# A change to a kernel

A Trainium2 kernel in Tile for eight cores. Each change is traced through the code before it is run; then its result is given, and at the end why.

## The inputs

From the reference program:

~~~python
D_MODEL = 1024
BATCH = 1
SEQ = 256
DEPTH = 2
HEAD_DIM = 64
D_MIX = D_MODEL
DN_HEADS = 6
DN_WIDTH = DN_HEADS * HEAD_DIM
FX_HEADS = 6
FX_WIDTH = FX_HEADS * HEAD_DIM
POOL_GROUPS = 4
POOL_WIDTH = D_MIX - DN_WIDTH - FX_WIDTH
POOL_GROUP_DIM = POOL_WIDTH // POOL_GROUPS
POOL_WINDOWS = (2, 4, 8, 16)
CONV_WIDTH = 4
DN_CHUNK = 64
FX_BLOCK = 128
D_FF = 2816
N_EXPERTS = 8
TOP_K = 2
D_FF_EXPERT = 1536
N_DENSE = (DEPTH + 1) // 2
N_MOE = DEPTH // 2
EPS = 1e-6
N_IN = 4 * DN_WIDTH + 2 * DN_HEADS + 3 * FX_WIDTH + FX_HEADS + POOL_WIDTH
kernel_name = 'hybrid_deltanet_fox_pool_moe'
F32 = jnp.float32
_drawn_inputs = setup_float32
def setup_float32(seed: int = 0) -> dict:
    key = jax.random.key(0)
    ks = list(jax.random.split(key, 32))
    counter = [0]
    def nk():
        counter[0] += 1
        return ks[counter[0] - 1]
    def nrm(shape, scale):
        return scale * jax.random.normal(nk(), shape, F32)
    def gain(shape):
        return 1.0 + nrm(shape, 0.05)
    L = DEPTH
    x = nrm((BATCH, SEQ, D_MODEL), 1.0)
    norm1 = gain((L, D_MODEL))
    w_in = nrm((L, D_MODEL, N_IN), D_MODEL ** -0.5)
    dn_conv = nrm((L, CONV_WIDTH, 3 * DN_WIDTH), CONV_WIDTH ** -0.5)
    dn_a_log = jnp.log(jax.random.uniform(nk(), (L, DN_HEADS), F32, 1.0, 16.0))
    dt0 = jnp.exp(jax.random.uniform(nk(), (L, DN_HEADS), F32, math.log(1e-3), math.log(1e-1)))
    dn_dt_bias = dt0 + jnp.log(-jnp.expm1(-dt0))
    dn_onorm = gain((L, HEAD_DIM))
    fx_qnorm = gain((L, HEAD_DIM))
    fx_knorm = gain((L, HEAD_DIM))
    fx_f_bias = 2.0 + nrm((L, FX_HEADS), 0.5)
    pool_w = nrm((L, POOL_GROUPS, POOL_GROUP_DIM, POOL_GROUP_DIM), POOL_GROUP_DIM ** -0.5)
    pool_scale = 1.0 + nrm((L, POOL_WIDTH), 0.1)
    w_out = nrm((L, D_MIX, D_MODEL), 0.5 * D_MIX ** -0.5)
    norm2 = gain((L, D_MODEL))
    ffn_gate = nrm((N_DENSE, D_MODEL, D_FF), D_MODEL ** -0.5)
    ffn_up = nrm((N_DENSE, D_MODEL, D_FF), D_MODEL ** -0.5)
    ffn_down = nrm((N_DENSE, D_FF, D_MODEL), 0.5 * D_FF ** -0.5)
    router = nrm((N_MOE, D_MODEL, N_EXPERTS), D_MODEL ** -0.5)
    moe_gate = nrm((N_MOE, N_EXPERTS, D_MODEL, D_FF_EXPERT), D_MODEL ** -0.5)
    moe_up = nrm((N_MOE, N_EXPERTS, D_MODEL, D_FF_EXPERT), D_MODEL ** -0.5)
    moe_down = nrm((N_MOE, N_EXPERTS, D_FF_EXPERT, D_MODEL), 0.5 * D_FF_EXPERT ** -0.5)
    return {'x': x, 'norm1': norm1, 'w_in': w_in, 'dn_conv': dn_conv, 'dn_a_log': dn_a_log,
            'dn_dt_bias': dn_dt_bias, 'dn_onorm': dn_onorm, 'fx_qnorm': fx_qnorm, 'fx_knorm': fx_knorm,
            'fx_f_bias': fx_f_bias, 'pool_w': pool_w, 'pool_scale': pool_scale, 'w_out': w_out,
            'norm2': norm2, 'ffn_gate': ffn_gate, 'ffn_up': ffn_up, 'ffn_down': ffn_down,
            'router': router, 'moe_gate': moe_gate, 'moe_up': moe_up, 'moe_down': moe_down}
def setup_float32(seed=0):
    import zlib
    import numpy as np
    out = dict(_drawn_inputs(seed))
    spreads = {}
    factors = {'fx_qnorm': 3.781, 'fx_knorm': 3.669}
    for name, (base, spread) in spreads.items():
        noise = np.random.default_rng([zlib.crc32(name.encode()), seed]).standard_normal(out[name].shape)
        drawn = base * np.exp(spread * noise) if base else spread * noise
        out[name] = __import__('jax').numpy.asarray(drawn.astype(out[name].dtype))
    for name, factor in factors.items():
        out[name] = (out[name] * factor).astype(out[name].dtype)
    return out
def setup_inputs():
    return {k: jnp.asarray(v).astype(jnp.bfloat16) for k, v in setup_float32(0).items()}
~~~

## The kernel

This version passes the check below. Parts that the changes do not touch are left out, as marked.

~~~python
import contextlib
import concourse.bass as bass
from concourse import mybir
F32 = mybir.dt.float32
BF = mybir.dt.bfloat16
I32 = mybir.dt.int32
AF = mybir.ActivationFunctionType
OP = mybir.AluOpType
AX = mybir.AxisListType
ET = mybir.EngineType
GROUPS = [list(range(8))]
AX8 = ("core_a", "core_b", "hbm")
EPS = 1e-6
NEG = -1.0e30
CLAMP = 40.0
LNEXP = "natural_log_exp_and_others"
def input_shard_spec():
    return {
        "w_out": (None, None, AX8),
        "ffn_gate": (None, None, AX8),
        "ffn_up": (None, None, AX8),
        "ffn_down": (None, AX8, None),
        "router": (None, AX8, None),
        "moe_gate": (None, AX8, None, None),
        "moe_up": (None, AX8, None, None),
        "moe_down": (None, AX8, None, None),
    }
def kernel(tc, ins, outs):
    nc = tc.nc
    with (
        tc.sbuf_pool(name="const", bufs=1) as cp,
        tc.sbuf_pool(name="work", bufs=1) as wp,
        tc.psum_pool(name="psum", bufs=2) as pp,
        nc.allow_low_precision("bf16 operands with fp32 accumulation"),
    ):
        with tc.manual_schedule(engines={ET.PE, ET.Activation, ET.DVE, ET.Pool}):
            _body(tc, nc, ins, outs[0], cp, wp, pp)
def _body(tc, nc, ins, out, cp, wp, pp):
    V, A, G, PE, SP = nc.vector, nc.scalar, nc.gpsimd, nc.tensor, nc.sync
    mm = PE.matmul
    def ct(shape, dt, name):
        return cp.tile(shape, dt, name=name)
    def wt(shape, dt, name, bufs=1):
        return wp.tile(shape, dt, name=name, tag=name, bufs=bufs)
    def ps(tag, shape, dt=F32):
        return pp.tile(shape, dt, name="ps_" + tag, tag=tag, bufs=1 if tag in ("c0", "c1") else 2)
    def rng(v, lo, hi):
        return nc.s_assert_within(v, lo, hi, skip_runtime_bounds_check_because="function of the core index in range(8)")
    def off(eng):
        pid = eng.partition_id()
        is6 = rng(eng.snap((pid * 43) >> 8), 0, 1)
        is7 = rng(eng.snap((pid + 1) >> 3), 0, 1)
        h = rng(eng.snap(pid - is6 - is7), 0, 5)
        return pid, is6, is7, h
    def spin(n, rhs=None, tag="pj"):
        w = 512 if rhs is None else 256
        p = ps(tag, [128, 512])
        for i in range(n):
            mm(p[:, 0:w], lhsT=warm[:, 0:128], rhs=warm[:] if rhs is None else rhs,
               start=True, stop=True)
    D = slice(0, 64)
    H = slice(64, 128)
# ... lines 63 to 68 left out
    xtok = cp.tile([128, 2, 1024], BF, name="xtok", tag="ag", bufs=3)
# ... lines 70 to 73 left out
    for l in range(2):
        W3.append(cp.tile([128, 8, 3, 128], BF, name=f"W3_{l}", tag=f"W3_{l}"))
# ... lines 76 to 78 left out
    def load_wab(l, e):
        e.dma_start(out=wab[:, l, :, 0:12], in_=wv[l][:, :, 1536:1548])
        e.dma_start(out=wab[:, l, :, 12:18], in_=wv[l][:, :, 2700:2706])
# ... lines 82 to 85 left out
    def load_pb3():
      for j, nm in enumerate(("dn_dt_bias", "dn_a_log", "fx_f_bias")):
        SP.dma_start(out=pb3[64:70, j, :], in_=ins[nm].rearrange("l h -> (l h)").unsqueeze(0).to_broadcast([6, 12]))
    pid, is6, is7, h = off(SP)
    def load_w3(l, b):
        if b == 0:
            o1 = h * 64 + is6 * (2706 - 320) + is7 * 128
            o2 = h * 64 + 1548 + is6 * (2770 - 1868) + is7 * 128
        else:
            o1 = h * 64 + 384 * b
            o2 = h * 64 + 1548 + 384 * b
        SP.dma_start(out=W3[l][:, :, b, 0:64], in_=wv[l][:, :, bass.ds(rng(SP.snap(o1), 0, 2898), 64)])
        SP.dma_start(out=W3[l][:, :, b, 64:128], in_=wv[l][:, :, bass.ds(rng(SP.snap(o2), 0, 2898), 64)])
    def load_w4(l):
        SP.dma_start(out=W4[l][:, :, 0:64], in_=wv[l][:, :, bass.ds(h * 64 + 1152, 64)])
# ... lines 101 to 113 left out
    SP.dma_start(out=stag[10:12, :], in_=ins["norm2"][:, bass.ds(pid * 128, 128)])
    pw0 = ct([128, 2, 64], BF, "pw0")
    SP.dma_start(out=pw0[:], in_=ins["pool_w"][:, bass.ds(is7 * 2, 2)].rearrange("l g c d -> (g c) l d"))
    Wrb = ct([128, 8], BF, "Wrb")
    SP.dma_start(out=Wrb[:], in_=ins["router"][0])
    Wo = [ct([128, 8, (128, 144)[l]], BF, f"Wo{l}") for l in range(2)]
    def load_wo(l):
        wo = ins["w_out"][l]
        SP.dma_start(out=Wo[l][0:64, 0:6, 0:128], in_=wo[0:384, :].rearrange("(k p) c -> p k c", p=64))
        SP.dma_start(out=Wo[l][64:128, 0:6, 0:128], in_=wo[384:768, :].rearrange("(k p) c -> p k c", p=64))
        SP.dma_start(out=Wo[l][:, 6:8, 0:128], in_=wo[768:1024, :].rearrange("(k p) c -> p k c", p=128))
# ... lines 125 to 137 left out
    gB = ct([128, 128], BF, "gB")
    SP.dma_start(out=gB[:], in_=ins["norm2"][1:2, bass.ds(pid * 128, 128)].to_broadcast([128, 128]))
    Mg = ct([128, 8, 1536], BF, "Mg")
    Mu = ct([128, 8, 1536], BF, "Mu")
# ... lines 142 to 145 left out
    def load_moe(k):
        SP.dma_start(out=Mg[:, k:k + 2, :], in_=mg[:, k:k + 2, :])
        SP.dma_start(out=Mu[:, k:k + 2, :], in_=mu[:, k:k + 2, :])
    def load_moe_mid():
        V.memset(Mg[0:1, 2:6:2, 0:1], 0.0)
        V.memset(Mu[0:1, 2:6:2, 0:1], 0.0)
        load_moe(2)
        load_moe(4)
    def load_moe_rest():
        V.memset(Mg[0:1, 0:8:6, 0:1], 0.0)
        V.memset(Mu[0:1, 0:8:6, 0:1], 0.0)
        V.memset(Md[0:1, 0:8:4, 0:1], 0.0)
        for k in (0, 6):
            load_moe(k)
        for k in (0, 4):
            SP.dma_start(out=Md[:, k:k + 4, :], in_=md[:, k:k + 4, :])
    def load_moe_last():
        V.memset(Md[0:1, 8, 0:1], 0.0)
        SP.dma_start(out=Md[:, 8:12, :], in_=md[:, 8:12, :])
# ... lines 165 to 171 left out
    R = slice(64, 70)
# ... lines 173 to 176 left out
    G.affine_select(out=e6[R, :], in_=e6[R, :], pattern=[[-1, 6]], compare_op=OP.is_equal,
                    fill=0.0, base=0, channel_multiplier=1)
    keep = ct([70, 256], BF, "keep")
    G.memset(keep[R, :], 1.0)
    TLF = ct([128, 128], F32, "TLF")
# ... lines 182 to 205 left out
    G.memset(bd[64:128, 64:128], 1.0 / 64)
    pwb = ct([128, 2, 128], BF, "pwb")
    U = ct([128, 2, 128], BF, "U")
    Vf = ct([128, 2, 128], BF, "Vf")
    for t in (pwb, U, Vf):
        G.memset(t[:], 0.0)
    G.memset(xrow[:], 0.0)
    ones16 = ct([128, 16], BF, "ones16")
    G.memset(ones16[:], 1.0)
    io_pf = ct([128, 1], F32, "io_pf")
    V.tensor_copy(io_pf[:], io_p[:])
    ident = ct([128, 128], BF, "ident")
    V.tensor_scalar(ident[:], io_i[:], io_pf[:], None, OP.is_equal)
    identf = ct([128, 128], F32, "identf")
    V.tensor_scalar(identf[:], io_i[:], io_pf[:], None, OP.is_equal)
    jb = ct([128, 8], I32, "jb")
    jf = ct([128, 8], F32, "jf")
    for i, sh in enumerate((1, 4)):
        V.tensor_scalar(jb[:, i:i + 1], io_p[:], sh, None, OP.arith_shift_right)
    V.tensor_copy(jf[:, 0:2], jb[:, 0:2])
    def rsqrt(o, i, scale=1.0, post=-0.5):
        A.activation(o, i, AF.Ln, bias=epst[0:o.shape[0], :], scale=scale)
        A.activation(o, o, AF.Exp, scale=post)
    xT0 = cp.tile([128, 8, 256], BF, name="xT0", tag="ag", bufs=3)
    lmask = ct([128, 3, 128], BF, "lmask")
    def block_masks():
        for i, b in enumerate((2, 16)):
            vi = wt([128, 128], F32, "vi", 2)
            G.iota(vi[:], pattern=[[1, 128 // b], [0, b]], base=0, channel_multiplier=0,
                   allow_small_or_imprecise_dtypes=True)
            G.tensor_scalar(lmask[:, 2 - 2 * i, :], vi[:], jf[:, i:i + 1], None, OP.is_equal)
    gT = ct([128, 8], F32, "gT")
    pg0 = ps("pj", [128, 8], BF)
    PE.transpose(pg0[:], stg0[:], ident[0:8, 0:8])
    V.tensor_copy(gT[:], pg0[:])
    junk = cp.tile([128, 8, 128], BF, name="junk", tag="agh", bufs=4)
    ss0 = ct([128, 2], F32, "ss0")
    for b in range(2):
        A.activation(junk[:].rearrange("p a b -> p (a b)"), xtok[:, b, :], AF.Square, accum_out=ss0[:, b:b + 1])
    rsqrt(ss0[:], ss0[:], 1.0 / 1024)
    stgA = ct([24, 64], BF, "stgA")
    for q, tag in enumerate(("c0", "c1", "fx", "pj")):
        if q == 2:
            V.tensor_copy(stgA[:], stga[:, bass.ds(hv * 64, 64)])
        px = ps(tag, [128, 2, 256], BF)
        for b in range(2):
            for k in range(2):
                PE.transpose(px[:, k, 128 * b:128 * b + 128],
                             xtok[:, b, (2 * q + k) * 128:(2 * q + k + 1) * 128], ident[:])
        for k in range(2):
            kk = 2 * q + k
            if kk not in (5, 7):
                V.tensor_scalar(xT0[:, kk, :], px[:, k, :], gT[:, kk:kk + 1], None, OP.mult)
            else:
                A.activation(xT0[:, kk, :], px[:, k, :], AF.Copy, scale=gT[:, kk:kk + 1])
    def w4_cols(l):
        for j, (c0, s0) in enumerate(((hv, 0), (hv + 6, 1), (hv + 12, 2))):
            V.tensor_copy(W4[l][:, :, 64 + s0:70:3], wab[:, l, :, bass.ds(c0, 1)].to_broadcast([128, 8, 2]))
    cdiag = ct([64, 24, 128], BF, "cdiag")
    G.memset(cdiag[:, 0:8, 64:128], 0.0)
    G.memset(cdiag[:, 16:24, 0:64], 0.0)
    sA_ = ct([64, 24], F32, "sA_")
    def conv_cols():
        p = ps("sx", [64, 24], BF)
        PE.transpose(p[:], stgA[:], ident[0:24, 0:24])
        return p
    def conv_diags(l):
        for b in (1, 0, 2):
            conv_diag(l, b)
    def conv_diag(l, b):
        r = b * 8 + l * 4
        t = l * 12 + b
        c0 = 64 if b == 2 else 0
        G.tensor_tensor(cdiag[:, r:r + 4, c0:c0 + 64], ident[0:64, 0:64].unsqueeze(1).to_broadcast([64, 4, 64]),
                        sA_[:, t:t + 10:3].unsqueeze(2).to_broadcast([64, 4, 64]), OP.mult)
    pcc = conv_cols()
    spin(2)
    dg = wt([128, 2, 128], F32, "dg")
    for b in range(2):
        V.tensor_scalar(dg[:, b, :], identf[:], ss0[:, b:b + 1], 16.0 * 1024, OP.mult, OP.mult)
    V.tensor_copy(sA_[:], pcc[:])
    conv_diag(0, 1)
    w4_cols(0)
    def ecol(i):
        return e6[R, i:i + 1]
    rc_ = ct([70, 18], F32, "rc_")
    def rcol(i):
        return rc_[R, i:i + 1]
    V.tensor_tensor(rcol(0), ecol(0), ecol(3), OP.add)
    V.tensor_tensor(rcol(1), ecol(1), ecol(4), OP.add)
    V.tensor_scalar(rcol(2), rcol(0), 2.0, -1.0, OP.mult, OP.add)
    V.tensor_scalar(rcol(3), rcol(1), -1.0, 1.0, OP.mult, OP.add)
    V.scalar_tensor_tensor(rcol(10), ecol(2), -1.0, ecol(5), OP.mult, OP.subtract)
    V.tensor_scalar(rcol(8), ecol(0), -1.0, None, OP.mult)
    V.tensor_copy(rcol(9), ecol(3))
    V.tensor_tensor(rcol(15), ecol(3), ecol(4), OP.add)
    V.tensor_scalar(bcol[R, :], ecol(4), -1.0, None, OP.mult)
    fb = ct([70, 1], F32, "fb")
    V.tensor_tensor(fb[R, :], ecol(5), ecol(4), OP.subtract)
    mP = ct([128, 128], BF, "mP")
    mF = ct([128, 128], BF, "mF")
    sel = ct([128, 5], F32, "sel")
    hsel = sel[:, 0:1]
    psel = ct([128, 1], F32, "psel")
    nhsel = ct([128, 1], F32, "nhsel")
    def scan_consts():
        V.tensor_scalar(mP[:], io_i[:], io_pf[:], NEG, OP.is_lt, OP.mult)
        V.tensor_scalar(keep[R, :], keep[R, :], rcol(3), None, OP.mult)
    def sel_consts():
        V.tensor_copy(sel[:], tab[:, :, bass.ds(pidv, 1)].rearrange("p a o -> p (a o)"))
        V.tensor_scalar(psel[:], hsel, -1.0, 1.0, OP.mult, OP.add)
        V.tensor_scalar(nhsel[:], hsel, -0.5, None, OP.mult)
    def attn_consts():
        V.tensor_scalar(mF[:], io_i[:], io_pf[:], NEG, OP.is_gt, OP.mult)
    def more_consts():
        V.tensor_scalar(TLF[R, :], TLF[R, :], ecol(5), None, OP.mult)
    pr0 = ps("fx", [128, 256])
    for b in range(2):
        mm(pr0[:, 128 * b:128 * b + 128], lhsT=onesr[:], rhs=dg[:, b, :], start=True, stop=True)
    r0 = wt([128, 256], F32, "r")
    A.copy(r0[:], pr0[:])
    def first_r():
        return r0
    win = sel[:, 4:5]
    ic16 = ct([128, 16], F32, "ic16")
    pt6 = ct([70, 6], F32, "pt6")
    ea = ct([70, 2], F32, "ea")
    def head_params():
        V.tensor_copy(pt6[R, :], pb3[R, :, :].rearrange("p j (l h) -> p (j l) h", l=2)[:, :, bass.ds(hv, 1)].rearrange("p a o -> p (a o)"))
        V.tensor_scalar(rc_[R, 4:6], pt6[R, 0:2], rcol(0), None, OP.mult)
        V.scalar_tensor_tensor(rc_[R, 4:6], pt6[R, 4:6], rcol(10), rc_[R, 4:6], OP.mult, OP.add)
        A.activation(ea[R, :], pt6[R, 2:4], AF.Exp)
    def counts():
        V.tensor_scalar(ic16[:], io_i[:, 0:16], 1.0, win, OP.add, OP.min)
        V.reciprocal(ic16[:], ic16[:])
    def rscales(l):
        G.tensor_scalar(rcol(11 + l), ea[R, l:l + 1], ecol(0), -1.0, OP.mult, OP.mult)
        G.tensor_scalar(rcol(6 + l), ea[R, l:l + 1], ecol(3), -1.0, OP.mult, OP.mult)
        G.tensor_tensor(rcol(6 + l), rcol(6 + l), fb[R, :], OP.add)
        G.tensor_tensor(rcol(16 + l), rcol(6 + l), rcol(15), OP.mult)
    def masks():
        G.tensor_tensor(lmask[:, 1, :], lmask[:, 0, :], lmask[:, 2, :], OP.subtract)
        same16 = wt([128, 128], BF, "same16")
        upper = wt([128, 128], BF, "upper")
        G.tensor_copy(same16[:], lmask[:, 0, :])
        G.tensor_tensor(lmask[:, 0, :], ident[:], lmask[:, 2, :], OP.subtract)
        G.tensor_scalar(upper[:], io_i[:], io_pf[:], None, OP.is_gt)
        G.tensor_tensor(lmask[:, 0, :], lmask[:, 0, :], upper[:], OP.mult)
        G.tensor_scalar(lmask[:, 2, :], same16[:], -1.0, 1.0, OP.mult, OP.add)
    sT = ct([128, 12], F32, "sT")
    pls_ = ct([128, 2], F32, "pls_")
    scol = ct([128, 2], F32, "scol")
    onq = ct([64, 2], F32, "onq")
    res0 = ct([128, 256], F32, "res0")
    def late_params():
        p = ps("sx", [128, 12], BF)
        PE.transpose(p[:], stag[0:12, :], ident[0:12, 0:12])
        A.copy(sT[:], p[:])
        G.tensor_scalar(sT[:, 0:2], sT[:, 0:2], 0.125, None, OP.mult)
        G.tensor_scalar(onq[:], sT[0:64, 4:6], hsel[0:64, :], None, OP.mult)
        G.tensor_scalar(pls_[:], sT[:, 6:8], psel[:], None, OP.mult)
        G.tensor_scalar(scol[:], pls_[:], hsel, None, OP.add)
        for part, c0 in ((D, 0), (H, 64)):
            G.tensor_tensor(pwb[part, :, c0:c0 + 64], pw0[part], psel[part, :].unsqueeze(2).to_broadcast([64, 2, 64]),
                            OP.mult)
    def residual():
        pidp = PE.partition_id()
        pr = ps("c0", [128, 256])
        for b in range(2):
            mm(pr[:, b * 128:(b + 1) * 128], lhsT=xtok[:, b, bass.ds(pidp * 128, 128)], rhs=ident[:],
               start=True, stop=True)
        A.copy(res0[:], pr[:])
    io1 = ct([128, 128], F32, "io1")
    tri = ct([128, 128], BF, "tri")
    onesb = ct([128, 128], BF, "onesb")
    RI = ct([128, 144], F32, "RI")
    Wr = RI[:, 128:136]
    Wr2 = ct([128, 16], BF, "Wr2")
    WoT = ct([128, 8, 128], BF, "WoT")
    Mr = ct([128, 8, 8], F32, "Mr")
    def moe_consts():
        rscales(1)
        G.tensor_scalar(io1[:], io_i[:], 1.0, None, OP.add)
        G.tensor_scalar(tri[:], io_i[:], io_pf[:], None, OP.is_ge)
        G.memset(onesb[:], 1.0)
        G.memset(RI[:, 136:144], 0.0)
        G.tensor_copy(RI[:, 0:128], identf[:])
        G.tensor_tensor(Wr, Wrb[:], sT[:, 11:12].to_broadcast([128, 8]), OP.mult)
        G.tensor_copy(Wr2[:, 0:8], Wr)
        G.tensor_tensor(Wr2[:, 8:16], Wr, Wr2[:, 0:8], OP.subtract)
    def transpose_wo():
        for q in range(2):
            p = ps("pj", [128, 4, 128], BF)
            for k in range(4):
                PE.transpose(p[:, k, :], Wo[1][:, 4 * q + k, 0:128], ident[:])
            (A.copy if q else V.tensor_copy)(WoT[:, 4 * q:4 * q + 4, :], p[:])
    def router_image():
        p = ps("sx", [128, 8, 16])
        for k in range(8):
            mm(p[:, k, :], lhsT=WoT[:, k, :], rhs=Wr2[:], start=True, stop=True)
        V.tensor_reduce(Mr[:], p[:].rearrange("p k (a e) -> p k e a", a=2), AX.X, OP.add)
        V.tensor_copy(Wo[1][:, :, 128:136], Mr[:])
        V.tensor_tensor(Wo[1][:, :, 136:144], Mr[:], Wo[1][:, :, 128:136], OP.subtract)
    def exchange(sends, name):
        with multi([d for d, *_ in sends]) as send:
            for d, src, kind, pat in sends:
                send(d, src, kind, pat)
    @contextlib.contextmanager
    def multi(dsts):
        with tc.collective(replica_groups=GROUPS, shared_outs=[d[:] for d in dsts], sems=len(dsts)) as cc:
            sems, pend = list(cc.sems), []
            def send(d, src, kind, pat):
                sem = sems.pop(0)
                inc = cc.remote_dma_broadcast_einops(d[:], src, remote_sem=sem, **{kind: pat})
                pend.append((sem, inc, d))
            def wait():
                for sem, inc, d in pend:
                    cc.wait_inc(sem, inc, acquire=[d[:]])
                pend.clear()
            send.wait = wait
            yield send
            wait()
    def agtile(name):
        return cp.tile([128, 8, 256], BF, name=name, tag="ag", bufs=3)
    def allgather(src, name):
        dst = agtile(name)
        exchange([(dst, src, "repeat", "R p f -> S p R f")], name)
        return dst
    th = [slice(0, 128), slice(128, 256)]
    def times_g(res, gcol):
        rg = wt([128, 256], F32, "rg")
        V.tensor_scalar(rg[:], res[:], gcol, None, OP.mult)
        return rg
    def share_x(parts_, res, rg, gcol, rname, name, side=None):
        xs = wt([128, 256], BF, "xs")
        nres = ct([128, 256], F32, rname)
        sq = wt([128, 256], BF, "sqs")
        p = ps("fx", [16, 256])
        for b in range(2):
            q = parts_(b)
            V.scalar_tensor_tensor(xs[:, th[b]], q[:], gcol, rg[:, th[b]], OP.mult, OP.add)
            V.tensor_tensor(nres[:, th[b]], q[:], res[:, th[b]], OP.add)
            A.activation(sq[:, th[b]], nres[:, th[b]], AF.Square)
        mm(p[:], lhsT=ones16[:], rhs=sq[:], start=True, stop=True)
        ssr = wt([16, 256], BF, "ssr")
        V.tensor_copy(ssr[:], p[:])
        if side:
            side()
        spin(2 if side else 3)
        spin(8, xs[:])
        dst = agtile(name)
        ssa = wt([128, 256], BF, "ssa")
        exchange([(dst, xs[:], "repeat", "R p f -> S p R f"),
                  (ssa, ssr[:], "repeat", "R p f -> S (R p) f")], name)
        return nres, dst, ssa
    def row_rms(ssa):
        p = ps("fx", [128, 256])
        mm(p[:], lhsT=onesh[:], rhs=ssa[:], start=True, stop=True)
        r = wt([128, 256], F32, "r")
        rsqrt(r[:], p[:])
        return r
    JB = ((0, 256, 0), (256, 128, 128))
    def mixer(l, xT, rfun, side=None):
        pad = wt([128, 3, 260], BF, "pad")
        G.memset(pad[:, :, 0:4], 0.0)
        t4 = wt([70, 256], F32, "t4")
        rx = wt([70, 257], F32, "rx")
        G.memset(rx[R, 256:257], 0.0)
        if l == 0:
            block_masks()
        sz = wt([64, 256], F32, "sz")
        gz = wt([64, 256], F32, "gz")
        qk = wt([128, 2, 256], BF, "qk")
        vT = wt([128, 256], BF, "vT")
        val = wt([70, 256], F32, "val")
        XR, XL, XLb = (xrow[:, i, :] for i in range(3))
        pj = {}
        def proj(b, tag):
            pj[b] = ps(tag, [128, 256])
            for k in range(8):
                mm(pj[b][:], lhsT=W3[l][:, k, b, :], rhs=xT[:, k, :], start=(k == 0), stop=(k == 7))
        def scaled(b):
            V.tensor_tensor(pad[:, b, 4:260], pj[b][:], r[:], OP.mult)
        pc = {}
        skra = wt([70, 256], F32, "sk")
        sk, ra = skra[D, :], skra
        sq = wt([128, 256], F32, "sq")
        def conv(b, tag):
            m = 64 if b == 1 else 128
            pc[b] = pc[0] if b == 2 else ps(tag, [m, 256])
            for tau in range(4):
                mm(pc[b][:], lhsT=cdiag[:, b * 8 + l * 4 + tau, 0:m], rhs=pad[D, b, 1 + tau:257 + tau],
                   start=(tau == 0 and b < 2), stop=(tau == 3 and b > 0))
        def sig(t, i, src=None):
            A.activation(t, t if src is None else src, AF.Ln if i == 1 else AF.Exp, **(
                dict(bias=1.0) if i == 1 else dict(scale=-1.0)))
        def clamped(t, b):
            V.tensor_scalar(t, pc[b][:], -CLAMP, None, OP.max)
        if l:
            load_moe_rest()
        pj[1] = ps("pj", [128, 256])
        for k in range(8):
            if l and k == 2:
                r = rfun()
            mm(pj[1][:], lhsT=W3[l][:, k, 1, :], rhs=xT[:, k, :], start=(k == 0), stop=(k == 7))
        if l == 0:
            r = rfun()
        if l == 0:
            head_params()
        scaled(1)
        G.tensor_copy(qk[H, 1, :], pad[H, 1, 4:260])
        if l == 0:
            conv_diag(0, 0)
            rscales(0)
            conv_diag(0, 2)
            scan_consts()
        p4 = ps("pj", [70, 256])
        for k in range(8):
            mm(p4[:], lhsT=W4[l][:, k, :], rhs=xT[:, k, :], start=(k == 0), stop=(k == 7))
        V.tensor_tensor(t4[:], p4[:], r[0:70, :], OP.mult)
        conv(1, "fx")
        if l == 0:
            sel_consts()
        A.activation(ra[R, :], t4[R, :], AF.Abs, scale=rcol(2), bias=rcol(4 + l))
        clamped(sk, 1)
        V.tensor_scalar(rx[R, 0:256], t4[R, :], rcol(2), rcol(4 + l), OP.mult, OP.add)
        sig(skra[:], 0)
        sig(skra[:], 1)
        sig(sk, 2)
        proj(0, "c0")
        if l == 0:
            masks()
        if l == 0:
            attn_consts()
        scaled(0)
        V.scalar_tensor_tensor(rx[R, 0:256], rx[R, 0:256], 0.0, ra[R, :], OP.max, OP.add)
        proj(2, "c1")
        conv(0, "sx")
        if l == 0:
            late_params()
        sqk = wt([128, 2, 256], BF, "sqk")
        rn = wt([128, 2, 256], F32, "rn")
        qn = wt([128, 2, 256], BF, "qn")
        V.tensor_tensor(qk[D, 1, :], sk, pc[1][:], OP.mult)
        V.tensor_tensor(sqk[:, 1, :], qk[:, 1, :], qk[:, 1, :], OP.mult)
        V.tensor_tensor_scan(val[R, :], keep[R, :], rx[R, 0:256], 0.0, OP.mult, OP.add)
        pn1 = ps("pj", [128, 256])
        mm(pn1[:], lhsT=bd[:], rhs=sqk[:, 1, :], start=True, stop=True)
        spin(2, tag="c0")
        px = ps("fx", [128, 2])
        for j in range(2):
            mm(px[:, j:j + 1], lhsT=rx[R, 1 + 128 * j:129 + 128 * j], rhs=rcol(16 + l), start=True, stop=True)
        rsqrt(rn[:, 1, :], pn1[:])
        e1 = wt([128, 2], F32, "e1")
        A.activation(e1[:], px[:], AF.Exp)
        G.tensor_copy(qk[H, 0, :], pad[H, 0, 4:260])
        A.activation(XL[R, :], val[R, :], AF.Identity, scale=rcol(11 + l), bias=rcol(9))
        V.tensor_scalar(XR[R, :], val[R, :], rcol(6 + l), rcol(8), OP.mult, OP.add)
        V.tensor_scalar(XLb[R, :], val[R, :], rcol(11 + l), rcol(15), OP.mult, OP.add)
        V.scalar_tensor_tensor(qn[:, 1, :], qk[:, 1, :], sT[:, 2 + l:3 + l], rn[:, 1, :], OP.mult, OP.mult)
        scaled(2)
        V.tensor_scalar(sz[:], t4[D, :], -CLAMP, None, OP.max)
        if l == 0:
            counts()
            more_consts()
        Z = 16
        xp = wt([128, Z + 256], F32, "xp")
        G.memset(xp[:, 0:Z], 0.0)
        G.tensor_copy(xp[:, Z:], pad[:, 0, 4:260])
        sA = wt([128, Z + 256], F32, "sA")
        tA = wt([128, Z + 256], F32, "tA")
        G.memset(sA[:, 0:1], 0.0)
        G.tensor_tensor(sA[:, 1:], xp[:, 1:], xp[:, 0:Z + 255], OP.add)
        for w, c in ((2, 1), (4, 2), (8, 3)):
            G.tensor_tensor(tA[:, w:], sA[:, 0:Z + 256 - w], sel[:, c:c + 1].to_broadcast([128, Z + 256 - w]), OP.mult)
            G.tensor_tensor(sA[:, w:], sA[:, w:], tA[:, w:], OP.add)
        def expo_mat(x_, lhs, js=(0, 1)):
            for j in js:
                c0, n, i0 = JB[j]
                mm(x_[:, c0:c0 + n], lhsT=lhs[:, 128 * j:128 * j + 128], rhs=XR[:, i0:i0 + n], start=True, stop=False)
                mm(x_[:, c0:c0 + 128], lhsT=ident[:], rhs=mP[:], start=False, stop=True)
        EP = wt([128, 384], BF, "EP")
        EU = wt([128, 512], BF, "EU")
        XU = ps("c0", [128, 512])
        mm(XU[:, 0:128], lhsT=XR[:, 0:128], rhs=XLb[:, 0:128], start=True, stop=False)
        mm(XU[:, 0:128], lhsT=ident[:], rhs=mF[:], start=False, stop=True)
        mm(XU[:, 256:384], lhsT=XR[:, 128:256], rhs=XLb[:, 128:256], start=True, stop=False)
        mm(XU[:, 256:384], lhsT=ident[:], rhs=mF[:], start=False, stop=True)
        A.activation(EU[:, 0:384].rearrange("p (a b) -> p a b", b=128)[:, 0:3:2, :],
                     XU[:, 0:384].rearrange("p (a b) -> p a b", b=128)[:, 0:3:2, :], AF.Exp)
        KK = ps("pj", [128, 512])
        mm(KK[:, 0:128], lhsT=qn[D, 1, 0:128], rhs=qn[D, 1, 0:128], start=True, stop=True)
        mm(KK[:, 128:384], lhsT=qn[D, 1, 128:256], rhs=qn[D, 1, :], start=True, stop=True)
        conv(2, "fx")
        XP = ps("fx", [128, 512])
        expo_mat(XP, XL, (0,))
        def diag(t):
            return t.rearrange("p (a b) -> p a b", a=2)[:, :, 0:128]
        def lm(i):
            return lmask[:, i, :].unsqueeze(1).to_broadcast([128, 2, 128])
        K0 = wt([128, 2, 128], BF, "K0")
        Sl0 = wt([128, 2, 128], BF, "Sl0")
        L1 = wt([128, 2, 128], BF, "L1")
        RH = wt([128, 2, 320], BF, "RH")
        L10 = RH[:, 1, 192:320]
        V.tensor_tensor(K0[:], diag(KK[:]), lm(0), OP.mult)
        for d in range(2):
            A.activation(Sl0[:, d, :], K0[:, d, :], AF.Copy, scale=e1[:, d:d + 1])
        S = wt([128, 2, 128], BF, "S")
        V.scalar_tensor_tensor(S[:], diag(KK[:]), -1.0, diag(EU[:]), OP.mult, OP.mult)
        V.tensor_tensor(L1[:], S[:], lm(1), OP.mult)
        clamped(sq[:], 0)
        sig(sq[:], 0)
        beta = wt([128, 2], F32, "beta")
        G.tensor_tensor(sA[:, Z:Z + 16], sA[:, Z:Z + 16], ic16[:], OP.mult)
        G.tensor_tensor(sA[:, Z + 16:], sA[:, Z + 16:], ic16[:, 15:16].to_broadcast([128, 240]), OP.mult)
        yp = wt([128, 256], BF, "yp")
        G.tensor_tensor(yp[:], sA[:, Z:], xp[:, Z:], OP.subtract)
        PT = wt([128, 2, 256], BF, "PT")
        pe = wt([128, 2, 256], BF, "pe")
        nmx = wt([128, 2], F32, "nmx")
        rs = wt([128, 2], F32, "rs")
        rd = wt([128, 2, 128], BF, "rd")
        FT = wt([128, 3, 128], BF, "FT")
        snd = wt([128, 256], BF, "snd")
        sc = [None, None]
        st = {}
        def forget(qb, c0):
            if c0 == 0:
                sc[qb] = ps("sx", [128, 256])
            last = c0 == 128 * qb
            mm(sc[qb][:, c0:c0 + 128], lhsT=TLF[:], rhs=XR[:, c0:c0 + 128], start=(c0 == 0), stop=False)
            if last:
                mm(sc[qb][:, c0:c0 + 128], lhsT=ident[:], rhs=mF[:], start=False, stop=False)
        def scores(qb):
            n = 128 * (qb + 1)
            mm(sc[qb][:, 0:n], lhsT=qn[H, 0, 128 * qb:128 * qb + 128], rhs=qn[H, 1, 0:n], start=False, stop=True)
        def rowmax(qb):
            n = 128 * (qb + 1)
            V.tensor_reduce(nmx[:, qb:qb + 1], sc[qb][:, 0:n], AX.X, OP.max, negate=True)
        def expo(qb):
            n = 128 * (qb + 1)
            A.activation(pe[:, qb, 0:n], sc[qb][:, 0:n], AF.Exp, bias=nmx[:, qb:qb + 1], accum_out=rs[:, qb:qb + 1])
        def norm(qb):
            V.reciprocal(rs[:, qb:qb + 1], rs[:, qb:qb + 1])
            if qb:
                A.activation(rd[:, qb, :], ident[:], AF.Copy, scale=rs[:, qb:qb + 1])
            else:
                V.tensor_scalar(rd[:, qb, :], ident[:], rs[:, qb:qb + 1], None, OP.mult)
        def after_a1():
            mm(XP[:, 384:512], lhsT=XR[:, 128:256], rhs=XLb[:, 0:128], start=True, stop=True)
            A.activation(EU[:, 128:256], XP[:, 384:512], AF.Exp)
            sig(sq[:], 1)
            sig(sq[:], 2)
            V.tensor_tensor(RH[:, :, 0:128], S[:], lm(2), OP.mult)
            V.scalar_tensor_tensor(L10, KK[:, 128:256], -1.0, EU[:, 128:256], OP.mult, OP.mult)
        def after_b1():
            px2 = ps("pj", [128, 2])
            for j in range(2):
                mm(px2[:, j:j + 1], lhsT=rx[R, 128 * j:128 * j + 128], rhs=bcol[R, :], start=True, stop=True)
            A.activation(beta[:], px2[:], AF.Exp)
            sig(sz[:], 0)
            V.tensor_tensor(vT[H], sq[H], pc[0][H], OP.mult)
            V.tensor_tensor(qk[D, 0, :], sq[D], pc[0][D], OP.mult)
        def after_c1():
            sig(sz[:], 1)
            ptv = ps("pj", [128, 2, 128], BF)
            for j in range(2):
                PE.transpose(ptv[:, j, 0:64], vT[H, 128 * j:128 * j + 128], ident[H, H])
            for j in range(2):
                PE.transpose(ptv[:, j, 64:128], pad[H, 2, 4 + 128 * j:132 + 128 * j], ident[H, H])
            st["ptv"] = ptv
            expo_mat(XP, XL, (1,))
            V.tensor_tensor(sqk[:, 0, :], qk[:, 0, :], qk[:, 0, :], OP.mult)
            V.tensor_scalar(RH[:, 0, 128:192], ptv[:, 0, 0:64], beta[:, 0:1], hsel, OP.mult, OP.mult)
        def after_d1():
            V.tensor_scalar(RH[:, 1, 128:192], st["ptv"][:, 1, 0:64], beta[:, 1:2], hsel, OP.mult, OP.mult)
            pn0 = ps("pj", [128, 256])
            mm(pn0[:], lhsT=bd[:], rhs=sqk[:, 0, :], start=True, stop=True)
            rsqrt(rn[:, 0, :], pn0[:])
            forget(1, 0)
        def after_a2():
            A.activation(EP[:], XP[:, 0:384], AF.Exp)
            V.tensor_scalar(Vf[:, :, 64:128], st["ptv"][:, :, 64:128], hsel, None, OP.mult)
            V.scalar_tensor_tensor(qn[:, 0, :], qk[:, 0, :], sT[:, l:l + 1], rn[:, 0, :], OP.mult, OP.mult)
            forget(1, 128)
            forget(0, 0)
        def after_b2():
            scores(1)
            scores(0)
            rowmax(1)
            sig(sz[:], 2)
            G.tensor_tensor(gz[:], sz[:], t4[D, :], OP.mult)
            G.tensor_scalar(gz[:], gz[:], onq[:, l:l + 1], pls_[D, l:l + 1], OP.mult, OP.add)
        def after_c2():
            expo(1)
            QK = ps("pj", [128, 512])
            for j, (c0, n, i0) in enumerate(JB):
                mm(QK[:, c0:c0 + n], lhsT=qn[D, 1, 128 * j:128 * j + 128], rhs=qn[D, 0, i0:i0 + n],
                   start=True, stop=True)
            st["QK"] = QK
            rowmax(0)
        def products():
            expo(0)
            V.tensor_tensor(PT[:, 0, :], st["QK"][:, 0:256], EP[:, 0:256], OP.mult)
            V.tensor_tensor(PT[:, 1, 0:128], st["QK"][:, 256:384], EP[:, 256:384], OP.mult)
            norm(1)
        def pools():
            st["po"] = [ps("pj", [128, 128]) for _ in range(2)]
            st["pf"] = ps("fx", [128, 256])
            for b in range(2):
                mm(st["po"][b][:], lhsT=pwb[:, l, :], rhs=yp[:, th[b]], start=True, stop=False)
            mm(st["pf"][:], lhsT=pwb[:, l, :], rhs=yp[:], start=True, stop=False)
        I_ = ident[:]
        MT, M_ = slice(0, 128), slice(128, 256)
        def stage(build, name, ws, spins=0, n=448):
            out_ = []
            for d, w in enumerate(ws):
                p = ps(f"c{d}", [128, w])
                build(p, d, w)
                t = wt([128, n], BF, f"{name}{d}")
                (V.tensor_copy if d == 0 else A.copy)(t[:, 0:w], p[:])
                out_.append(t)
            for _ in range(spins):
                mm(XP[:, 384:512], lhsT=warm[:, 0:128], rhs=warm[:, 0:128], start=True, stop=True)
            return out_
        def acc(o, *terms):
            for i, (a_, b_) in enumerate(terms):
                mm(o, lhsT=a_, rhs=b_, start=(i == 0), stop=(i == len(terms) - 1))
        def square(t):
            def build(p, d, w):
                z = t[d][:, 256:w]
                acc(p[:, 256:w], (I_, z), (t[d][:, MT], z))
                acc(p[:, M_], (t[d][:, MT], t[d][:, M_]))
                acc(p[:, MT], (t[d][:, M_], t[d][:, MT]))
            return build
        def last_square(t):
            def build(p, d, w):
                z = t[d][:, 256:w + 128]
                acc(p[:, 128:w], (I_, z), (t[d][:, MT], z))
                acc(p[:, MT], (t[d][:, M_], t[d][:, MT]))
            return build
        def first1(p, d, w):
            s0 = Sl0[:, d, :]
            acc(p[:, 256:384], (I_, I_), (s0, I_))
            acc(p[:, M_], (I_, L1[:, d, :]), (s0, L1[:, d, :]))
            acc(p[:, MT], (L1[:, d, :], I_), (L1[:, d, :], s0))
        def final1(p, d, w):
            z = G1[d][:, 128:256]
            acc(p[:], (z, I_), (z, G1[d][:, MT]))
        def first2(p, d, w):
            acc(p[:, 128:w], (T[d][:], RH[:, d, 0:w - 128]))
            acc(p[:, MT], (RH[:, d, 0:128], T[d][:]))
        E1 = stage(first1, "ea", (384, 384), spins=1)
        after_a1()
        F1 = stage(square(E1), "eb", (384, 384))
        after_b1()
        G1 = stage(last_square(F1), "ec", (256, 256), n=320, spins=1)
        after_c1()
        T = stage(final1, "ed", (128, 128), n=128, spins=1)
        after_d1()
        E2 = stage(first2, "ea", (320, 448))
        after_a2()
        F2 = stage(square(E2), "eb", (320, 448), spins=2)
        after_b2()
        G2 = stage(last_square(F2), "ec", (192, 320), spins=2, n=320)
        after_c2()
        def fox0():
            ppt = ps("fx", [128, 3, 128])
            for i, (qb, k0) in enumerate(((0, 0), (1, 0), (1, 128))):
                mm(ppt[:, i, :], lhsT=pe[:, qb, k0:k0 + 128], rhs=rd[:, qb, :], start=True, stop=True)
            V.tensor_tensor(og[:, th[0]], pos_[0][D], gz[:, th[0]], OP.mult)
            V.tensor_copy(FT[:], ppt[:])
        def fox():
            pf = st["pf"]
            mm(pf[:], lhsT=Vf[:, 0, :], rhs=FT[:, 0:2, :].rearrange("p a b -> p (a b)"), start=False, stop=False)
            mm(pf[:, 128:256], lhsT=Vf[:, 1, :], rhs=FT[:, 2, :], start=False, stop=True)
        y = [G2[d][:, 128:192] for d in range(2)]
        W2 = G2[1][:, 192:320]
        pu = ps("c0", [128, 64])
        acc(pu[:], (I_, y[0]), (G2[0][:, MT], y[0]))
        V.tensor_copy(U[:, 0, 0:64], pu[:])
        pw_ = ps("c1", [128, 192])
        acc(pw_[:, 0:128], (W2, I_), (W2, G2[1][:, MT]))
        mm(pw_[:, 128:192], lhsT=I_, rhs=y[1], start=True, stop=False)
        mm(pw_[:, 128:192], lhsT=G2[1][:, MT], rhs=y[1], start=False, stop=False)
        WT = wt([128, 128], BF, "WT")
        A.copy(WT[:], pw_[:, 0:128])
        products()
        for _ in range(4):
            mm(XP[:, 384:512], lhsT=warm[:, 0:128], rhs=warm[:, 0:128], start=True, stop=True)
        mm(pw_[:, 128:192], lhsT=WT[:], rhs=U[:, 0, 0:64], start=False, stop=True)
        V.tensor_copy(U[:, 1, 0:64], pw_[:, 128:192])
        norm(0)
        pools()
        pos_ = st["po"]
        for b in range(2):
            mm(pos_[b][:], lhsT=U[:, 0, :], rhs=PT[:, 0, th[b]], start=False, stop=(b == 0))
        mm(pos_[1][:], lhsT=U[:, 1, :], rhs=PT[:, 1, 0:128], start=False, stop=True)
        osq = wt([128, 256], BF, "osq")
        og = wt([70, 256], F32, "sk")[0:64, :]
        rno = wt([70, 256], F32, "ra")[0:64, :]
        A.activation(osq[:, 0:128], pos_[0][:], AF.Square)
        A.activation(osq[:, 128:256], pos_[1][:], AF.Square)
        fox0()
        pn2 = ps("c0", [128, 256])
# ... lines 812 to 816 left out
        A.activation(rno[:], rno[:], AF.Exp, scale=nhsel[D, :])
        A.activation(snd[H], st["pf"][H], AF.Copy, scale=scol[H, l:l + 1])
        V.tensor_tensor(snd[D, :], og[:], rno[:], OP.mult)
        spin(6)
# ... lines 821 to 824 left out
    def wout(o, b):
        p = ps(("c0", "c1")[b], [128, 128])
        for k in range(8):
            mm(p[:], lhsT=Wo[0][:, k, :], rhs=o[:, k, th[b]], start=(k == 0), stop=(k == 7))
        return p
    snd = mixer(0, xT0, first_r)
    residual()
    rg = times_g(res0, sT[:, 10:11])
    spin(2)
    o = allgather(snd[:], "o0")
    res1, xT, ssa = share_x(lambda b: wout(o, b), res0, rg, sT[:, 10:11], "res1", "xg1")
    moe_consts()
    rg = times_g(res1, sT[:, 9:10])
    hid = wt([128, 3, 256], BF, "hid")
    c0 = 0
# ... lines 840 to 861 left out
    parts = [cp.tile([128, 8, 128], BF, name=f"part{t}", tag="agh", bufs=4) for t in range(2)]
    rcs = [cp.tile([128, 8, 128], BF, name=f"rc0{t}", tag="agh", bufs=4) for t in range(2)]
# ... lines 864 to 866 left out
    def down(t, i, js):
        c0, n_, tag = pieces[t, i]
        if js[0] == 0:
            pds[t, i] = ps(tag, [128, n_, 128])
        for j in js:
            n = (128, 128, 96)[j]
            for c in range(n_):
                mm(pds[t, i][:, c, :], lhsT=Wd[0:n, j, 128 * (c0 + c):128 * (c0 + c) + 128],
                   rhs=hid[0:n, j, 128 * t:128 * t + 128], start=(j == 0 and c == 0), stop=(j == 2 and c == n_ - 1))
    def emit(t, i):
        c0, n_, _ = pieces[t, i]
        (V.tensor_copy if i == 1 else A.copy)(parts[t][:, c0:c0 + n_, :], pds[t, i][:])
# ... lines 879 to 893 left out
    def total(t):
        p = ps(("c0", "c1")[t], [128, 128])
        for k in range(8):
            mm(p[:], lhsT=ident[:], rhs=rcs[t][:, k, :], start=(k == 0), stop=(k == 7))
        return p
    res2, xT, ssa = share_x(total, res1, rg, sT[:, 9:10], "res2", "xg2", router_image)
    pts = []
    def router_base():
        for b in range(2):
            pts.append(ps(("c0", "c1")[b], [128, 144]))
            mm(pts[b][:], lhsT=res2[:, th[b]], rhs=RI[:], start=True, stop=False)
    snd = mixer(1, xT, lambda: row_rms(ssa), router_base)
    o = allgather(snd[:], "o1")
    CAP = 96
# ... lines 908 to 911 left out
    for b in range(2):
        for k in range(8):
            mm(pts[b][:], lhsT=o[:, k, th[b]], rhs=Wo[1][:, k, :], start=False, stop=(k == 7))
        A.activation(sq3[:, b, :], pts[b][:, 0:128], AF.Square, accum_out=lgs[:, b, 8:9])
        V.tensor_reduce(lgs[:, b, 0:8], pts[b][:, 128:144].rearrange("p (a e) -> p e a", a=2), AX.X, OP.add)
        if b == 0:
            V.tensor_tensor(xs3[:, b, :], pts[b][:, 0:128], gB[:], OP.mult)
    V.tensor_tensor(xs3[:, 1, :], pts[1][:, 0:128], gB[:], OP.mult)
    l6 = ct([128, 8, 18], F32, "l6")
    x6 = cp.tile([128, 8, 2, 128], BF, name="x6", tag="ag", bufs=3)
# ... lines 922 to 927 left out
    lgt = ct([128, 2, 9], F32, "lgt")
    V.tensor_reduce(lgt[:].rearrange("p a b -> p (a b)"), l6[:].rearrange("p r f -> p f r"), AX.X, OP.add)
    rcl = ct([128, 2], F32, "rcl")
    A.activation(rcl[:].unsqueeze(2), lgt[:, :, 8:9], AF.Ln, bias=epst[:], scale=1.0 / 1024)
    A.activation(rcl[:], rcl[:], AF.Exp, scale=-0.5)
    m8 = ct([128, 2, 8], F32, "m8")
# ... lines 934 to 936 left out
    inb = ct([128, 2], BF, "inb")
    V.tensor_tensor(inb[:].unsqueeze(2), mine, m8[:, :, 1:2], OP.is_ge)
    pcs = ps("fx", [128, 2])
    mm(pcs[:, 0:1], lhsT=tri[:], rhs=inb[:, 0:1], start=True, stop=True)
# ... lines 941 to 951 left out
    late = cp.tile([128, 8, 3, 128], BF, name="late", tag="W3_0")
# ... lines 953 to 955 left out
    def crowd():
        pc8 = ps("fx", [128, 8])
        for b in range(2):
            mm(pc8[:], lhsT=onesb[:], rhs=in8[:, b, :], start=(b == 0), stop=(b == 1))
        V.tensor_reduce(cntf[:], pc8[0:1, :], AX.X, OP.max)
        V.tensor_copy(cnt[:], cntf[:])
    def gates():
        V.tensor_tensor(d3[:, :, 0:1], mine, m8[:, :, 0:1], OP.subtract)
        V.tensor_tensor(d3[:, :, 1:2], m8[:, :, 1:2], m8[:, :, 0:1], OP.subtract)
        for b in range(2):
            A.activation(d3[:, b, :], d3[:, b, :], AF.Exp, scale=rcl[:, b:b + 1])
        V.tensor_scalar(den[:], d3[:, :, 1:2], 1.0, None, OP.add)
        V.reciprocal(den[:], den[:])
        V.tensor_tensor(gate[:].unsqueeze(2), d3[:, :, 0:1], den[:], OP.mult)
        V.tensor_tensor(gate[:], gate[:], inb[:], OP.mult)
    pga = cp.tile([CAP, 8, 2, 128], BF, name="pga", tag="ag", bufs=3)
    rcs = [cp.tile([CAP, 8, 64], BF, name=f"rc1{h}", tag="agh", bufs=4) for h in range(2)]
    fin = ct([128, 2, 128], BF, "fin")
    fo_t = cp.tile([128, 8, 3, 128], BF, name="fo_t", tag="W3_1")
    fo_f = fo_t[:].rearrange("p a b c -> p (a b c)")
    fos = [fo_f[:, 1024 * b:1024 * b + 1024].rearrange("p (k c) -> p k c", k=8) for b in range(2)]
    def expert(base, send):
        po_ = pcs
        if base:
            po_ = wt([128, 2], F32, "posb")
            V.tensor_scalar(po_[:], pos[:], -float(base), None, OP.add)
        Pm = wt([128, 2, CAP], BF, "Pm")
        for b in range(2):
# ... lines 984 to 1003 left out
        if not base:
            V.tensor_tensor(in8[:], lgt[:, :, 0:8], m8[:, :, 1:2].to_broadcast([128, 2, 8]), OP.is_ge)
        PgT = wt([CAP, 2, 128], BF, "PgT")
        hm = latef[:, 0:12 * CAP].rearrange("p (a b) -> p a b", a=12)
# ... lines 1008 to 1052 left out
    def store():
        for b in range(2):
            SP.dma_start(out=out[0, 128 * b:128 * b + 128, :], in_=fos[b][:].rearrange("p k c -> p (k c)"))
# ... lines 1056 to 1062 left out
    with tc.If(over[0] > CAP):
        for base in (CAP, 2 * CAP):
            with multi([pga] + rcs) as send:
                po = expert(base, send)
                for b, h in po:
                    f = fin[:, b, 64 * h:64 * h + 64]
                    V.tensor_tensor(f, po[b, h][:], f, OP.add)
        with multi(fos) as send:
            for b in range(2):
# ... lines 1072 to 1074 left out
~~~

## The check

Each version is built for the chip and then run in the instruction-level simulator with its race detector on. The run must end, and the outputs must be finite and agree with the reference within bounds. A version can fail by a data race, a semaphore race, a deadlock, NaN or inf, wrong values, a read of memory that it has not written, or a refusal by the build. The simulator fills memory that was never written with NaN and refuses most reads of bytes that still belong to an earlier tile. Tile gives a tile its slot at its first write; tiles of one tag take their slots in the order in which the code first writes them, while other ready work may be reordered; a deadlock over slots is found when the kernel is built.

## Change 1, to the kernel above

~~~diff
--- before.py
+++ after.py
@@ -361,12 +361,13 @@
         p = ps("sx", [128, 12], BF)
         PE.transpose(p[:], stag[0:12, :], ident[0:12, 0:12])
         A.copy(sT[:], p[:])
-        G.tensor_scalar(sT[:, 0:2], sT[:, 0:2], 0.125, None, OP.mult)
-        G.tensor_scalar(onq[:], sT[0:64, 4:6], hsel[0:64, :], None, OP.mult)
-        G.tensor_scalar(pls_[:], sT[:, 6:8], psel[:], None, OP.mult)
-        G.tensor_scalar(scol[:], pls_[:], hsel, None, OP.add)
+    def late_scales():
+        V.tensor_scalar(sT[:, 0:2], sT[:, 0:2], 0.125, None, OP.mult)
+        V.tensor_scalar(onq[:], sT[0:64, 4:6], hsel[0:64, :], None, OP.mult)
+        V.tensor_scalar(pls_[:], sT[:, 6:8], psel[:], None, OP.mult)
+        V.tensor_scalar(scol[:], pls_[:], hsel, None, OP.add)
         for part, c0 in ((D, 0), (H, 64)):
-            G.tensor_tensor(pwb[part, :, c0:c0 + 64], pw0[part], psel[part, :].unsqueeze(2).to_broadcast([64, 2, 64]),
+            V.tensor_tensor(pwb[part, :, c0:c0 + 64], pw0[part], psel[part, :].unsqueeze(2).to_broadcast([64, 2, 64]),
                             OP.mult)
     def residual():
         pidp = PE.partition_id()
@@ -566,7 +567,6 @@
         scaled(2)
         V.tensor_scalar(sz[:], t4[D, :], -CLAMP, None, OP.max)
         if l == 0:
-            counts()
             more_consts()
         Z = 16
         xp = wt([128, Z + 256], F32, "xp")
@@ -658,6 +658,9 @@
             sig(sq[:], 1)
             sig(sq[:], 2)
             V.tensor_tensor(RH[:, :, 0:128], S[:], lm(2), OP.mult)
+            if l == 0:
+                late_scales()
+                counts()
             V.scalar_tensor_tensor(L10, KK[:, 128:256], -1.0, EU[:, 128:256], OP.mult, OP.mult)
         def after_b1():
             px2 = ps("pj", [128, 2])
~~~

### Trace

1. The diff, in order.
 - Hunk 1: `late_params` keeps the transpose and `A.copy(sT[:], p[:])`. A new function `late_scales` takes the scaling of `sT[:, 0:2]` and the writes of `onq`, `pls_`, `scol` and `pwb`, moved from `G` to `V`. It adds no tiles, PSUM banks, tags or explicit semaphores.
 - Hunk 2: `counts()` leaves the `if l == 0` block after `scaled(2)`; `more_consts()` stays.
 - Hunk 3: inside `after_a1`, between the `RH[:, :, 0:128]` product and the `L10` product, `late_scales()` and `counts()` are called when `l == 0`.

2. Hunk 1, operand legality on the Vector engine.
 - All operands are const-pool SBUF tiles, so no PSUM rule is met.
 - `pls_` reads `sT[:, 6:8]` with scalar `psel[:]`, both starting at partition 0. `onq` reads `sT[0:64, 4:6]` with `hsel[0:64, :]`, also both at 0.
 - `pwb[part, :, c0:c0 + 64]` reads `pw0[part]` and `psel[part, :]`. For `D` both start at partition 0, for `H` both at 64. The Trainium skill, under VectorE, warns of two SBUF inputs that start in different quadrants; here they share one.
 - Shapes: `pw0[part]` is [64, 2, 64], the broadcast is [64, 2, 64], and the output slice is [64, 2, 64]. These operands are legal.

3. Hunk 1, are the inputs of `late_scales` written first?
 - `sT` comes from `A.copy(sT[:], p[:])` in `late_params`, called after `conv(0, "sx")`, well before `after_a1`.
 - `sel` (hence `hsel`) and `psel` come from `sel_consts()`, called after `conv(1, "fx")`.
 - `pw0` comes from a DMA at the start, and `pwb` is cleared by `G.memset(t[:], 0.0)` in the setup.
 - Every input has an earlier writer, and the Pool-to-Vector dependence on `pwb` is one that Tile tracks.

4. Hunk 1, are the outputs of `late_scales` still written before their readers?
 - `sT[:, 0:2]`: the reader is `V.scalar_tensor_tensor(qn[:, 0, :], qk[:, 0, :], sT[:, l:l + 1], ...)` in `after_a2`. The calls run `after_a1`, `after_b1`, `after_c1`, `after_d1`, `after_a2`, so the scaling comes first.
 - The earlier read of `sT` for `qn[:, 1, :]` uses columns 2 and 3, which `late_scales` leaves alone.
 - `onq` and `pls_`: read in `after_b2`, later.
 - `pwb`: read in `pools()`, later still.
 - `scol`: read by `A.activation(snd[H], ..., scale=scol[H, l:l + 1])` near the end of the mixer.
 - For `l == 1` nothing is recomputed; columns 0:2 of `sT` were scaled for both layers at once. The scaling runs once, so 0.125 is not applied twice. No reader is overtaken here.

5. Hunks 2 and 3, `counts()`. Its lines are `V.tensor_scalar(ic16[:], io_i[:, 0:16], 1.0, win, OP.add, OP.min)` and `V.reciprocal(ic16[:], ic16[:])`.
 - Inputs: `io_i` is from setup, and `win = sel[:, 4:5]` is from `sel_consts()`. Both are ready at either place.
 - Does every reader of `ic16` come after `after_a1`? The readers are on Pool: `G.tensor_tensor(sA[:, Z:Z + 16], sA[:, Z:Z + 16], ic16[:], OP.mult)` and the next line, with `ic16[:, 15:16].to_broadcast([128, 240])`.
 - Their place in the text is straight after `beta = wt([128, 2], F32, "beta")` in the body of `mixer`, not inside a nested function. They are therefore traced as the body runs.
 - `after_a1` is only defined further down. It is called after `E1 = stage(first1, "ea", (384, 384), spins=1)`, which follows all those definitions.

6. The first mixer call by hand, `l = 0`. The traced order is `scaled(2)`, `sz`, `more_consts()`, the pool sums `xp` and `sA`, the exponent matrices, `K0`, `Sl0`, `S`, `L1`, `clamped(sq[:], 0)`, the two Pool products with `ic16`, `yp`, then stage `E1`, then `after_a1` with `counts()`. So the reads of `ic16` come before its first write.
 - Could another line have written it? `ic16 = ct([128, 16], F32, "ic16")` is the only allocation, its bufs is 1, and `counts` holds its only writes in the printed code. No omitted range lies between that allocation and these two Pool reads, and omitted lines before the allocation cannot use the name.
 - Could scheduling put the write first? Dependencies follow the traced accesses, so a write traced after a read is a write-after-read edge: the write waits for the read, not the reverse. A tile gets its slot at its first write, so at this read `ic16` has no written contents under its name.
 - For `l = 1` the tile would be filled, but the fault has already been met in layer 0.

7. What the read yields. `sA[:, Z:]` times unwritten bytes goes into `yp`, then through `pwb` in `pools()`, so NaN would spread into `st["po"]` and `st["pf"]`. The unwritten read itself comes before any such product. Whether the build or the simulator reports it, the fault is a read of a tile never written.

8. Hunk 3, neighbours on Vector. Before the insertion is the `RH` product, after it the `L10` product, which reads `KK[:, 128:256]` and `EU[:, 128:256]`. The inserted lines write none of these, and each tile that they write first (`onq`, `pls_`, `scol`, `ic16`) is the only one of its tag, so slot order under any tag is unchanged. `KK` keeps its "pj" slot a little longer; the next "pj" allocations, two-buffered, do not feed the inserted lines, so no wait cycle arises.

9. Weighing. The move of the scales is sound in operands and order. The move of `counts()` is not: on every schedule, layer 0 reads `ic16` before any instruction writes it. The forecast is a failure by a read of never-written memory, with NaN only as its consequence.

Verdict before the run: it reads memory that it has not written, or goes out of bounds (chance of passing: 3 in 100).

### Result

The version read memory that it had not written, or went out of bounds.

~~~text
concourse.bass_interp.WorkerFailure: Worker process crashed during simulation: 1 (exit code 1), 2 (exit code 1), 3 (exit code 1), 4 (exit code 1), 5 (exit code 1), 6 (exit code 1), 7 (exit code 1), 8 (exit code 1)
Worker 1 raised RuntimeError: Attempt to read data for sbuf tensor ic16_324 (id: 67) accessed memory that's uninitialized
(The other workers' errors are in this exception's `raised`, and on stderr.)
~~~

## Trying a fix

Steps 5 and 6 found this fault. The message names `ic16_324`, the tile `ic16`, uninitialized when worker 1 reads it: the Pool products before `yp` read it in layer 0, while `counts()` now runs only in `after_a1`. The repair must put `counts()` ahead of those products; its place after `scaled(2)` does, and `late_scales()` can stay.

~~~diff
--- before.py
+++ after.py
@@ -568,4 +568,5 @@
         V.tensor_scalar(sz[:], t4[D, :], -CLAMP, None, OP.max)
         if l == 0:
+            counts()
             more_consts()
         Z = 16
@@ -661,5 +662,4 @@
             if l == 0:
                 late_scales()
-                counts()
             V.scalar_tensor_tensor(L10, KK[:, 128:256], -1.0, EU[:, 128:256], OP.mult, OP.mult)
         def after_b1():
~~~

`ic16` is written in layer 0 before the two Pool products are traced, so they wait for it. The moved scales stay on Vector in `after_a1`; their inputs `sT`, `sel`, `psel`, `pw0` and the cleared `pwb` come earlier, their readers later. No tile, bank or semaphore count is added. The remaining risk is a reader of `onq`, `pls_`, `scol` or `pwb` in a left-out line, or a fault that the first crash hid; both look unlikely. Chance of passing: 93 in 100.

The patched version passed the check.

The run confirms that `counts()` ahead of the pool sums ends the read of unwritten memory, and that `late_scales()` on Vector in `after_a1` passes in the simulator; the patched version was not run on a chip. The patch cures the fault and adds no order beyond what the kernel had before the change. It gives up the later place of `counts()`. The forecast's word on left-out readers was a guess.

## Why change 1 failed

The rule that decides the case comes from the check: products such as these two on Pool may not read memory that was never written. Dependencies follow the order of the code, so a write that comes after a read can only be held behind it. Before the change, `counts()` stood after `scaled(2)`, ahead of both Pool products, and that order alone protected them.

A run on a chip could go wrong too (not run): the code would scale the pooled sums of layer 0 by whatever bytes the slot held, and `yp` feeds the output.

The trace in hindsight. The forecast was right. Step 6 decided it, by placing the two `ic16` products ahead of the first call of `after_a1`; step 5 had listed those readers. One remark in step 6 is too strong: omitted lines before the allocation could define a function that names `ic16` and runs later, as `spin` names `warm` before it is assigned. Left-out lines 821 to 824 also stand before the first `mixer` call, and any of them outside `mixer` would run before the two reads. The conclusion stands, since the message reports `ic16` uninitialized at the read, and no printed call before the two reads writes it. The message settles that the checker stops at the read itself, so the NaN of step 7 is only a consequence. The patched version keeps `late_scales()` in `after_a1`, which bears out steps 2 to 4 and the Vector neighbours of step 8 in the simulator. No second fault showed.

To carry over. When a call that fills a constant is moved into a nested stage function, find where that function is called and check that every reader, in the enclosing body and in other functions, on any engine, comes after that call the first time the body runs.
